# A change to a kernel

A Trainium2 kernel in raw Bass. Each change is traced through the code before it is run; then its result is given, and at the end why.

## The inputs

From the reference program:

~~~python
D_MODEL = 1024
BATCH = 1
SEQ = 512
DEPTH = 2
CHUNK = 64
Q_BLOCK = 128
EPS = 1e-6
ROPE_THETA = 10000.0
CONV_DIM = D_MODEL
CONV_W = 3
SSD_HEADS = 16
SSD_HEAD_DIM = 64
SSD_DIM = SSD_HEADS * SSD_HEAD_DIM
SSD_GROUPS = 2
SSD_STATE = 64
SSD_CONV_W = 4
SSD_CONV_DIM = SSD_DIM + 2 * SSD_GROUPS * SSD_STATE
IN_EVEN = 3 * CONV_DIM + SSD_DIM + SSD_CONV_DIM + SSD_HEADS
MIX_EVEN = CONV_DIM + SSD_DIM
DIFF_HEADS = 8
DIFF_HEAD_DIM = 64
D_FF = 2816
N_EXPERTS = 8
TOP_K = 2
MOE_BLOCK = 128
N_EVEN = (DEPTH + 1) // 2
N_ODD = DEPTH // 2
kernel_name = "hybrid_conv_ssd_diffattn_moe_trunk"
~~~

The reference program's inputs, by name, type and shape:

~~~text
x: float32 [1, 512, 1024]
even_norm_mix: float32 [1, 1024]
even_w_in: float32 [1, 1024, 5392]
even_conv_w: float32 [1, 3, 1024]
ssd_conv_w: float32 [1, 4, 1280]
ssd_conv_b: float32 [1, 1280]
ssd_dt_bias: float32 [1, 16]
ssd_a_log: float32 [1, 16]
ssd_d: float32 [1, 16]
ssd_norm_g: float32 [1, 1024]
even_w_out: float32 [1, 2048, 1024]
even_norm_ffn: float32 [1, 1024]
ffn_w_gate: float32 [1, 1024, 2816]
ffn_w_up: float32 [1, 1024, 2816]
ffn_w_down: float32 [1, 2816, 1024]
odd_norm_mix: float32 [1, 1024]
attn_w_qkv: float32 [1, 1024, 3072]
attn_q_norm: float32 [1, 64]
attn_k_norm: float32 [1, 64]
attn_lambda_q1: float32 [1, 64]
attn_lambda_k1: float32 [1, 64]
attn_lambda_q2: float32 [1, 64]
attn_lambda_k2: float32 [1, 64]
attn_sub_norm: float32 [1, 128]
attn_w_o: float32 [1, 1024, 1024]
odd_norm_ffn: float32 [1, 1024]
moe_w_router: float32 [1, 1024, 8]
moe_w_gate: float32 [1, 8, 1024, 2816]
moe_w_up: float32 [1, 8, 1024, 2816]
moe_w_down: float32 [1, 8, 2816, 1024]
~~~

## The kernel

This version passes the check below. Parts that the changes do not touch are left out, as marked.

~~~python
import math
import numpy as np
import concourse.bass as bass
from concourse import mybir
F32 = mybir.dt.float32
F32R = mybir.dt.float32r
BF16 = mybir.dt.bfloat16
I32 = mybir.dt.int32
U32 = mybir.dt.uint32
ALU = mybir.AluOpType
ACT = mybir.ActivationFunctionType
AX = mybir.AxisListType
P = 128
D = 1024
SEQ = 512
NT = SEQ // P
KD = D // P
EPS = 1e-6
LINE = 1024
INFO = 8
ROW = D + INFO
# ... lines 22 to 37 left out
GROUP = 32
# ... lines 39 to 48 left out
S_CHUNKS = 6
S_RAW = 8
# ... lines 51 to 75 left out
def build_trunk(nc, t, h_slots):
# ... lines 77 to 82 left out
    x_sb, o = place("x_sb", [P, NT, D], F32, 0)
# ... lines 84 to 90 left out
    gain, o = place("gain", [P, D], F32, o)
    htmp, o = place("htmp", [P, D], F32, o)
    ident, o = place("ident", [P, P], F32, o)
    t_incl, o = place("t_incl", [P, P], F32, o)
    t_gt, o = place("t_gt", [P, P], F32, o)
    ones, o = place("ones", [P, P], F32, o)
# ... lines 97 to 99 left out
    scratch = (o + LINE - 1) // LINE * LINE
    xbcT, o = place("xbcT", [P, XBC_TILES, SEQ], F32, scratch)
# ... lines 102 to 118 left out
    w_dt = cbm[:].rearrange("p a (b c) -> p (a b) c", c=GROUP)
    o_xs = scratch + XBC_TILES * SEQ * 4 + NT * D * 4
# ... lines 121 to 124 left out
    x_feat, _ = place("x_feat", [P, KD, SEQ], F32, scratch + XBC_TILES * SEQ * 4)
    root_sb, root_sq = gain[:, 0:SEQ], gain[:, SEQ:2 * SEQ]
    y_gain, _ = place("y_gain", [P, D], F32, scratch)
    htmp3, o2 = place("htmp3", [P, D], F32, scratch + 65536 - D * 4)
    normed = {2: (htmp, htmp3), 3: (htmp, htmp3)}
    ff_hi, o = place("ff_hi", [P, HALF_FT, SEQ], F32R, scratch)
# ... lines 131 to 133 left out
    q_tok, o = place("q_tok", [P, NT, D], F32, scratch)
    k_tok, o = place("k_tok", [P, NT, D], F32, o)
    v_tok, o = place("v_tok", [P, NT, D], F32, o)
    trig, o = place("trig", [P, NT, 2, 32], F32, o)
    rot_c, o = place("rot_c", [P, 2, NT, HD], F32, o)
    rot_s, o = place("rot_s", [P, 2, NT, HD], F32, o)
    att_small, o = place("att_small", [P, 8 * HD], F32, o)
    head_ss, o = place("head_ss", [P, 64], F32, o)
    rot_tmp, rot_sum = htmp[:, 0:SEQ], htmp[:, SEQ:2 * SEQ]
    sq_tmp, _ = place("sq_tmp", [P, SEQ], F32, scratch + 65536 - 4096)
    qT, o = place("qT", [P, KD, SEQ], F32, o_b)
    kT, o = place("kT", [P, KD, SEQ], F32, o)
    probs, o = place("probs", [P, 2, 2, SEQ], F32, scratch)
    diff, o = place("diff", [P, 2, SEQ], F32, o)
    diffT, o = place("diffT", [P, 2, SEQ], F32, o)
    soft, o = place("soft", [P, 4, 8], F32, scratch + 65536)
    mask, _ = place("mask", [P, P + 64], BF16, o)
    o_tok, o = place("o_tok", [P, NT, D], F32, scratch + NT * D * 4)
    h_tok, _ = place("h_tok", [P, NT, ROW], F32, 5 * NT * D * 4 - NT * INFO * 4)
    hT, _ = place("hT", [P, KD, SEQ], F32, 3 * NT * D * 4)
    sq_dump, _ = place("sq_dump", [P, D], F32, scratch)
    ps = nc.alloc_psum_tensor("ps", [P, 8, 512], F32)
    def tile_of(n, j):
        return NT - 1 - j if n == 4 else j
    def flat(ap):
        return ap.bitcast(F32)
    sems = {}
    def sem(name):
        sems[name] = nc.alloc_semaphore(name)
# ... lines 163 to 171 stand in the diff
    feat_hi, feat_lo, diag_made, root_spread = sem("feat_hi"), sem("feat_lo"), sem("diag_made"), sem("root_spread")
    rms_done, h_ready = sem("rms_done"), sem("h_ready")
    turned, hi_ev, lo_ev = sem("turned"), sem("hi_ev"), sem("lo_ev")
    xbc_conv, xbc_silu = sem("xbc_conv"), sem("xbc_silu")
    dt_evac, dt_turned, dt_exp = sem("dt_evac"), sem("dt_turned"), sem("dt_exp")
    dt_made = sem("dt_made")
    z_evac = sem("z_evac")
    sums_done = sem("sums_done")
    cg_evac, cghv_ready, bg_used, ya_hi, ya_lo = (sem("cg_evac"), sem("cghv_ready"), sem("bg_used"),
                                                  sem("ya_hi"), sem("ya_lo"))
    xs_turned, c_apart, seg_done = sem("xs_turned"), sem("c_apart"), sem("seg_done")
    xs_evac, es_ready, seg_exp = sem("xs_evac"), sem("es_ready"), sem("seg_exp")
    spans_ready, xdt_ready, xw_ready = sem("spans_ready"), sem("xdt_ready"), sem("xw_ready")
    mix_ready, ssd_out, state_ready = sem("mix_ready"), sem("ssd_out"), sem("state_ready")
    dx_ready, y_evac, y_sq, y_rms = sem("dx_ready"), sem("y_evac"), sem("y_sq"), sem("y_rms")
    acc_evac, v_evac = sem("acc_evac"), sem("v_evac")
    ff_silu, ff_mul, ff_hi_done, ff_lo_done = sem("ff_silu"), sem("ff_mul"), sem("ff_hi_done"), sem("ff_lo_done")
    lam_exp, qk_sq, qk_rms, qk_ready = sem("lam_exp"), sem("qk_sq"), sem("qk_rms"), sem("qk_ready")
    qk_root = sem("qk_root")
    qkv_done, qk_turned, qk_evac = sem("qkv_done"), sem("qk_turned"), sem("qk_evac")
    scores_done, bias_ready, exp_done, diff_ready = (sem("scores_done"), sem("bias_ready"),
                                                     sem("exp_done"), sem("diff_ready"))
    diff_turned, diffT_ready, heads_out, heads_evac = (sem("diff_turned"), sem("diffT_ready"),
                                                       sem("heads_out"), sem("heads_evac"))
    o_sq, o_rms, o_normed = sem("o_sq"), sem("o_rms"), sem("o_normed")
    tile_sum = sem("tile_sum")
    moe_rms, h_made, h_turned, hT_made = sem("moe_rms"), sem("h_made"), sem("h_turned"), sem("hT_made")
    hT_last, router_ready, lgT_done, lgT_kept = sem("hT_last"), sem("router_ready"), sem("lgT_done"), sem("lgT_kept")
    items = [(pair, i) for half in range(2) for i in range(NT) for pair in range(4 * half, 4 * half + 4)]
# ... lines 201 to 221 left out
    for half in range(2):
# ... lines 223 to 233 left out
    for s, at in enumerate((scratch, scratch + 24576, NT * D * 4 + 24576, NT * D * 4)):
# ... lines 235 to 240 left out
    w_router, o = place("w_router", [P, KD, GROUP], F32, scratch + 57344)
# ... lines 242 to 245 left out
    assert o <= scratch + 65536 - D * 4
    gain_col = cols[:, R_GAIN:R_GAIN + KD]
    routed = sem("routed")
    lgT, _ = place("lgT", [P, SEQ], F32, scratch + 8192)
    moe_ss = rt[:, 0:16]
# ... lines 251 to 260 left out
    def norm_h(dve, tt):
        dve.wait_ge(moe_rms, tt + 1)
        r = moe_ss[:, 4 + tt:5 + tt]
        dve.reciprocal(r, r)
        dve.drain()
        dve.scalar_tensor_tensor(h_tok[:, tt, 0:D], x_sb[:, tt, :], r, gain[:], ALU.mult, ALU.mult).then_inc(h_made, 1)
    block = nc.Block()
    block.__enter__()
    @block.sync
    def _(sp):
        def load_x(tt):
            sp.dma_start(x_sb[:, tt, :], t["x"][0, tt * P:(tt + 1) * P, :]).then_inc(x_in[tt], 16)
        def load_features(j):
            sp.dma_start(x_feat[:, 2 * j:2 * j + 2, :],
                         t["x_features"][2 * j * P:2 * (j + 1) * P, :].rearrange("(k p) n -> p k n", p=P)).then_inc(feat_in[j], 16)
# ... lines 276 to 284 left out
        def load_gain(k):
            sp.wait_ge(h_ready, NT * (k - 1))
            sp.dma_start(gain[:], gains[k][0].partition_broadcast(P)).then_inc(gain_in, 16)
        zero_blocks = range(0, h_slots.shape[0], P)
        for u in range(N_UNITS):
# ... lines 290 to 312 left out
            if u == U_OUT + 3:
                sp.wait_ge(xs_turned, NT)
                sp.dma_start(y_gain[:], gains[1][0].partition_broadcast(P)).then_inc(gain_in, 16)
# ... lines 316 to 329 left out
    @block.tensor
    def _(pe):
# ... lines 332 to 342 left out
        def token_out(g, u0, depth, source, between=None, tiles=range(NT)):
# ... lines 344 to 389 left out
        def turn(n, tt, source):
            pe.wait_ge(h_ready, NT * (n - 1) + tt + 1)
            for half in range(2):
# ... lines 393 to 396 left out
                for j in range(4):
                    c = (4 * half + j) * P
                    mm = pe.transpose(ps[:, bank, j * P:(j + 1) * P], source(tile_of(n, tt))[:, c:c + P], ident[:])
# ... lines 400 to 470 left out
        def turn_qk(n, bank):
            source, pair = (q_tok, k_tok)[n // 8], n % 8
            pe.wait_ge(qk_ready, 4 * (n // 4) + 4)
            for tt in range(NT):
                mm = pe.transpose(ps[:, bank, tt * P:(tt + 1) * P], source[:, tt, pair * P:(pair + 1) * P], ident[:])
# ... lines 476 to 493 left out
        def turn_diff(n):
# ... lines 495 to 500 left out
            for b in range(i + 1):
                mm = pe.transpose(ps[:, 2, b * P:(b + 1) * P], diff[:, n % 2, b * P:(b + 1) * P], ident[:])
# ... lines 503 to 516 left out
        def turn_o(j, half):
# ... lines 518 to 523 left out
            for b in range(4):
                c = (4 * half + b) * P
                mm = pe.transpose(ps[:, turn_bank(j, half), b * P:(b + 1) * P], o_tok[:, j, c:c + P], ident[:])
            mm.then_inc(turned, 1)
        def out_piece(j, i, bank):
# ... lines 529 to 531 left out
            if i == 0 and 0 < j < NT - 1:
                pe.wait_ge(acc_evac, 40 + j)
# ... lines 534 to 546 left out
        def keep_clock(n):
            for _ in range(n):
                pe.matmul(ps[:, 7, 0:P], ones[:], t_incl[:], start=True, stop=True)
# ... lines 550 to 568 left out
        def spread_roots():
            pe.wait_ge(diag_made, 1)
            for tt in range(NT):
                mm = pe.matmul(ps[:, 6, tt * P:(tt + 1) * P], ones[:], root_diag[:, tt, :], start=True, stop=True)
# ... lines 573 to 576 left out
        for k in range(KD):
            g = slice(GROUP * (k % 4), GROUP * (k % 4) + GROUP)
# ... lines 579 to 591 left out
        def running_sums(i, tile):
            if (i, tile) == (3, 2):
# ... lines 594 to 598 left out
                for kind, summed in enumerate((t_incl, t_gt, ones)):
# ... lines 600 to 602 left out
        def ssd_first(c):
# ... lines 604 to 611 left out
            for f in range(KD):
                pe.transpose(ps[:, 4 + f // 4, (f % 4) * P:(f % 4 + 1) * P], xbcT[:, f, ts], ident[:])
            pe.wait_ge(c_apart, c + 1)
            pe.matmul(ps[:, 3, P:3 * P], xbcT[:, KD, ts], cbm[:].rearrange("p g t -> p (g t)"), start=True, stop=True)
            pe.transpose(ps[:, 3, 0:P], xbcT[:, KD, ts], ident[:]).then_inc(xs_turned, 1)
# ... lines 617 to 672 left out
        def turn_two(n, freed):
            pe.wait_ge(acc_evac, freed)
# ... lines 675 to 677 left out
        for half in range(2):
            u0 = U_FF + half * FF_HALF
            if half:
                pe.wait_ge(acc_evac, 12)
            else:
                first_features(2, u0, lambda i: pe.wait_ge(acc_evac, 5 + i))
# ... lines 684 to 688 left out
            if half:
                pe.wait_ge(acc_evac, 16)
# ... lines 691 to 699 left out
        first_two_by_two(3, U_QKV, lambda tt: pe.wait_ge(acc_evac, 21 + tt))
        for g in range(1, 4):
            for half in range(2):
                for i in range(4):
                    for tt in (2 * half, 2 * half + 1):
                        if i == 0:
                            pe.wait_ge(acc_evac, 24 + 4 * (g - 1) + tt + 1)
# ... lines 707 to 712 left out
        def last_keys(n):
            pe.wait_ge(acc_evac, 38 + n % 2 + 1)
# ... lines 715 to 722 left out
        for i in range(4):
            for tt in (0, 1):
                if i == 0:
                    pe.wait_ge(acc_evac, 36 + tt + 1)
# ... lines 727 to 768 left out
        pe.wait_ge(acc_evac, 43)
# ... lines 770 to 779 left out
        def turn_x(tt):
            pe.wait_ge(acc_evac, 45 + tt)
            for half in range(2):
# ... lines 783 to 785 left out
                for j in range(4):
                    c = (4 * half + j) * P
                    mm = pe.transpose(ps[:, 4 + i % 4, j * P:(j + 1) * P], x_sb[:, tt, c:c + P], ident[:])
                mm.then_inc(h_turned, 1)
        def route(tt):
            pe.wait_ge(hT_made, 2 * tt + (2 if tt < NT - 1 else 1))
            for k in range(KD):
                if tt == NT - 1 and k == 4:
                    pe.wait_ge(hT_last, 1)
                g = slice(GROUP * (k % 4), GROUP * (k % 4) + GROUP)
# ... lines 796 to 827 left out
    @block.scalar
    def _(act):
# ... lines 830 to 842 left out
        def root_mean_square(k, tt, dump):
            act.drain()
            act.activation(dump, x_sb[:, tt, :], ACT.Square, accum_out=stat[:, 8 * k + tt:8 * k + tt + 1])
# ... lines 846 to 848 left out
        def turned_high(n, hi, u0, scale=1.0, last_two=None):
# ... lines 850 to 887 left out
        for k in range(KD):
            if k % 2 == 0:
                act.wait_ge(feat_in[k // 2], 16)
# ... lines 891 to 893 left out
        for tt in range(NT):
            act.wait_ge(x_in[tt], 16)
# ... lines 896 to 899 left out
        def silu_xbc(f):
            act.wait_ge(xbc_conv, f + 1)
            act.activation(xbcT[:, f, :], xbc_acc[:, f % 2, :], ACT.Silu).then_inc(xbc_silu, 1)
# ... lines 903 to 905 left out
        for g in range(2):
# ... lines 907 to 910 left out
            for tt in range(NT):
                act.activation(zs[:, tt, 512 * g:512 * g + 512], ps[:, 4 * g + tt, :], ACT.Silu,
# ... lines 913 to 960 left out
        norm_by_tile(1, 2, U_FF, lambda tt: act.wait_ge(acc_evac, 5 + tt))
        for half in range(2):
            u0 = U_FF + half * FF_HALF
            for f in range(HALF_FT):
# ... lines 965 to 968 left out
                act.activation(ff_gate[:, n % 2, :], ps[:, HID_BANK[half] + 2 * (n % 2), :], ACT.Silu).then_inc(ff_silu, 1)
# ... lines 970 to 976 left out
        norm_by_tile(2, 3, U_QKV, lambda tt: act.wait_ge(acc_evac, 21 + tt))
# ... lines 978 to 1071 left out
        def moe_roots(tt):
            act.wait_ge(acc_evac, 45 + tt)
            act.drain()
            act.activation(sq_dump[:], x_sb[:, tt, :], ACT.Square, accum_out=moe_ss[:, tt:tt + 1])
            act.drain()
            act.activation(moe_ss[:, 4 + tt:5 + tt], moe_ss[:, tt:tt + 1], ACT.Sqrt, scale=1.0 / D,
# ... lines 1078 to 1092 left out
    @block.gpsimd
    def _(pool):
# ... lines 1095 to 1110 left out
        pool.memset(ones[:], 1.0)
        pool.memset(ident[:], 0.0)
        pool.drain()
        pool.affine_select(ident[:], ident[:], [[-1, P]], ALU.not_equal, 1.0, base=0, channel_multiplier=1)
        pool.affine_select(t_incl[:], ones[:], [[1, P]], ALU.is_ge, 0.0, base=0, channel_multiplier=-1)
        pool.affine_select(t_gt[:], ones[:], [[-1, P]], ALU.is_gt, 0.0, base=0, channel_multiplier=1)
# ... lines 1117 to 1169 left out
        for half in range(2):
# ... lines 1171 to 1196 left out
    @block.vector
    def _(dve):
# ... lines 1199 to 1206 left out
        def add_tile(g, tt, c0):
            xx = x_sb[:, tt, c0:c0 + 512]
            dve.tensor_tensor(xx, ps[:, 4 * (g % 2) + tt, :], xx, ALU.add).then_inc(acc_evac, 1)
        def norm_tile(k, n, tt):
# ... lines 1211 to 1216 left out
            dve.scalar_tensor_tensor(normed[n][tt % 2][:], x_sb[:, tt, :], r, gain[:], ALU.mult,
                                     ALU.mult).then_inc(h_ready, 1)
        def add_and_norm(k, g, last_unit):
            n = (0, 2, 3)[k]
            dve.wait_ge(gain_in, 16 * n)
# ... lines 1222 to 1238 left out
        def add_to_x(g, last_unit, c0):
            dve.wait_ge(unit_used, last_unit + 1)
            for tt in range(NT):
                xx = x_sb[:, tt, c0:c0 + 512]
                dve.tensor_tensor(xx, ps[:, 4 * (g % 2) + tt, :], xx, ALU.add).then_inc(acc_evac, 1)
# ... lines 1244 to 1258 left out
        for tt in range(NT):
# ... lines 1260 to 1263 left out
            ins = dve.tensor_scalar(root_diag[:, tt, :], ident[:], r, None, ALU.mult)
        ins.then_inc(diag_made, 1)
        dve.reduce_sum(dt_back[:], ident[:].rearrange("p (q r) -> p r q", q=4)[:, 0:SSD_HEADS, :], AX.X)
# ... lines 1267 to 1334 left out
        half = slice(64, P)
        dve.wait_ge(masks_ready, 2)
        dve.reduce_sum(own_head, ident[:].rearrange("p (q r) -> p r q", q=4)[:, 0:SSD_HEADS, :], AX.X)
# ... lines 1338 to 1440 left out
        dve.wait_ge(gain_in, 16)
# ... lines 1442 to 1454 left out
        for half in range(2):
# ... lines 1456 to 1494 left out
        for g in range(4):
            dst, i = (q_tok, k_tok)[g // 2], g // 2
            for tt in range(NT):
# ... lines 1498 to 1508 left out
                dve.tensor_tensor(tmp[:, :, 32:64], bank[:, :, 0:32],
                                  s3[:, 32:64].unsqueeze(1).to_broadcast([P, 8, 32]), ALU.mult).then_inc(acc_evac, 1)
# ... lines 1511 to 1556 left out
        def add_out(j, bank):
# ... lines 1558 to 1561 left out
            xx = x_sb[:, j, 0:512]
            dve.tensor_tensor(xx, ps[:, bank, :], xx, ALU.add).then_inc(acc_evac, 1)
# ... lines 1564 to 1588 left out
        def moe_norm(tt):
            norm_h(dve, tt)
# ... lines 1591 to 1606 left out
        dve.reduce_sum(same_expert, ident[:].rearrange("p (j r) -> p r j", j=4)[:, 0:E, :], AX.X)
        dve.drain()
        dve.tensor_tensor(w_router[:, :, 0:E], w_router[:, :, 0:E], gain_col.unsqueeze(2).to_broadcast([P, KD, E]), ALU.mult
                          ).then_inc(router_ready, 1)
        for tt in (0, 1):
            dve.wait_ge(tile_sum, 10 + tt)
            add_tile(G_WO + 1, tt, 512)
        dve.wait_ge(gain_in, 64)
        dve.wait_ge(lo_done, N_UNITS)
        moe_norm(0)
        moe_norm(1)
        dve.wait_ge(tile_sum, 12)
        add_tile(G_WO + 1, 2, 512)
        keep_logits(0)
        moe_norm(2)
        keep_logits(1)
        best_two(0)
        dve.memset(rt[:, 296:304], 1.0)
        dve.tensor_scalar(rt[:, 632:640], iota_e, -1.0, float(E - 1), ALU.mult, ALU.add)
        dve.wait_ge(unit_used, N_UNITS)
        add_tile(G_WO + 1, 3, 512)
        best_two(1)
        keep_logits(2)
        dve.wait_ge(h_turned, 8)
        dve.tensor_copy(hT[:, 4:KD, 3 * P:4 * P], ps[:, 7, :].rearrange("p (a b) -> p a b", a=4)).then_inc(hT_last, 1)
        keep_logits(3)
        back_logits(2)
        dve.max(best(2), lg(2))
        back_logits(3)
        dve.max(best(3), lg(3))
# ... lines 1637 to 1650 stand in the diff
    xT_next, o = place("xT_next", [P, KD, CAP], F32, o)
    yT, o = place("yT", [P, KD, CAP], F32, o)
    assert o <= 5 * NT * D * 4 - NT * INFO * 4
    sum_rows, o = place("sum_rows", [P, D], F32, 5 * NT * D * 4)
    sum_rows2, o = place("sum_rows2", [P, D], F32, o)
    o = 6 * NT * D * 4
    o_hid = o
    hid, o = place("hid", [P, FT, CAP], F32, o)
    silu_g, o = place("silu_g", [P, 2, CAP], F32, o)
    x_rows, o = place("x_rows", [P, ROW], F32, o)
    x_rows2, o = place("x_rows2", [P, ROW], F32, o)
    y_rows, o = place("y_rows_sb", [P, D], F32, o)
    y_rows2, o = place("y_rows2_sb", [P, D], F32, o)
    assert o <= 8 * NT * D * 4
    first_info, o2 = place("first_info", [P, 2, INFO], F32, soft_end)
    pass_info, o2 = place("pass_info", [P, 4, 2], F32, o2)
    rest_info, o2 = place("rest_info", [P, 4, 2], F32, o2)
    out_rows = out[0]
    last_rows, _ = place("last_rows", [P, D], F32, scratch + 65536 - D * 4)
    last_sums, _ = place("last_sums", [P, D], F32, 5 * NT * D * 4 + 2 * D * 4)
    place_no, o3 = place("place_no", [P, CAP], F32, scratch + 49152)
    pick, _ = place("pick", [P, NT, CAP], F32, o3)
    w_home = (scratch, scratch + 24576, NT * D * 4 + 24576, NT * D * 4)
    s_home = [w_home[i // 3] + 8192 * (i % 3) for i in range(6)] + [0, 8192]
    s_raw = [place(f"s_raw{i}", [P, 2, 1024], F32, s_home[i])[0] for i in range(S_RAW)]
    s_hi = [place(f"s_hi{i}", [P, 1024], F32R, w_home[2 + i // 3] + 8192 * (i % 3))[0] for i in range(S_HL)]
    s_lo = [place(f"s_lo{i}", [P, 1024], F32R, w_home[2 + i // 3] + 8192 * (i % 3) + 4096)[0] for i in range(S_HL)]
    s_silu, o_s = place("s_silu", [P, 2, 512], F32, 4 * NT * D * 4)
    s_hid, o_s = place("s_hid", [P, 2, 512], F32, o_s)
# ... lines 1680 to 1684 left out
    rest_silu, o_s = place("rest_silu", [P, 2, P], F32, o_s)
    rest_hid, o_s = place("rest_hid", [P, P], F32, o_s)
    rest_hidT, o_s = place("rest_hidT", [P, 2, P], F32, o_s)
    assert o_s <= o_hid + (FT + 2) * CAP * 4
    s_x1_lo, _ = place("s_x1_lo", [P, KD, P], F32R, scratch + 65536 - D * 4)
    s_x0_hi, o_s = place("s_x0_hi", [P, KD, P], F32R, 8 * NT * D * 4)
    s_x0_lo, _ = place("s_x0_lo", [P, KD, P], F32R, o_s)
    s_x_hi, s_x_lo = (s_x0_hi, s_x1_hi), (s_x0_lo, s_x1_lo)
    def cut(lo, n):
        return rt[:, lo:lo + n]
    table_spare, logits, tops = cut(8, 4), cut(16, 32), cut(48, 32)
    chosen, onehot = cut(80, 8), cut(96, 64)
    sel, rank, cnt = cut(160, 32), cut(192, 32), cut(224, 8)
    more, end, first_more = cut(232, 8), cut(240, 8), cut(248, 8)
    slot_f, gate, iota_e, iota_w, ones8 = cut(256, 8), cut(264, 8), cut(272, 8), cut(280, 16), cut(296, 8)
    key, sorted_key = cut(304, 8), cut(312, 8)
    work, gdiff = cut(320, 64), cut(384, 12)
    pass_e, pos = cut(400, 8), cut(416, 8)
    width_e, base_e, delta_e, over = cut(424, 8), cut(432, 8), cut(440, 8), cut(600, 32)
    steps, first_e, back_no = cut(448, 128), cut(88, 8), cut(632, 8)
    swap, keep, top_g, mine = cut(576, 4), cut(580, 4), cut(584, 8), cut(592, 4)
    slot_i, extra_i = idx[:, 0:8], idx[:, 16:17]
    token_f, part_no, extra_no, lower = cut(396, 4), cut(596, 1), cut(597, 1), cut(598, 1)
    gate_diff, gate_exp, sel_made, ranked = sem("gate_diff"), sem("gate_exp"), sem("sel_made"), sem("ranked")
    routing, scattered = sem("routing"), sem("scattered")
    ORDER_MADE, EXTRAS_MADE, SLOTS_MADE = 1, 2, 3
    rows_got, pool_step = sem("rows_got"), sem("pool_step")
    x_turned, x_copied, xT_made = sem("x_turned"), sem("x_copied"), sem("xT_made")
    tile_done, silu_done, hid_made = sem("tile_done"), sem("silu_done"), sem("hid_made")
    down_done, acc_read = sem("down_done"), sem("acc_read")
    y_turned, y_copied = sem("y_turned"), sem("y_copied")
    first_in, info_got = sem("first_in"), sem("info_got")
# ... lines 1717 to 1727 stand in the diff
    def infos_through(w):
        return 2 * min(w, RESTS) + max(0, w - RESTS)
    def sums_through(w):
        return 2 * min(w, RESTS) + max(0, min(w, E - 1) - RESTS)
    def small_x_turned(t):
        return 2 * WIDE + 1 + t + min(t, 1)
    def main_uses(s):
        return (WIDE * ROUNDS - s + WSLOTS - 1) // WSLOTS
    def extra_uses(s):
        return (ROUNDS - s + WSLOTS - 1) // WSLOTS
    def chunk_units(r):
        return 4 if r < S_CHUNKS - 1 else FT % 4
    def gate_unit(t, r):
        return t * S_UNITS + sum(2 * chunk_units(q) + (chunk_units(q - 1) if q else 0) for q in range(r))
    def up_unit(t, r):
        return gate_unit(t, r) + chunk_units(r)
# ... lines 1744 to 1750 stand in the diff
    def turned_bank(t, r):
        return 6 if t == 0 else 6 + r % 2
    def same_banks(t, r):
        return (t == 0 and r > 0) or (t == 1 and r <= 2)
    def wait_low(eng, u):
        eng.wait_ge(s_low, u + 1)
    def low_part(eng, u):
        eng.wait_ge(s_high, u + 1)
        return eng.tensor_tensor(s_lo[u % S_HL][:], s_raw[u // 2 % S_RAW][:, u % 2, :], s_hi[u % S_HL][:].bitcast(F32),
                                 ALU.subtract)
    def n_extra(eng):
        return eng.value_load(extra_i[0:1, :], min_val=0, max_val=EXTRA)
    @block.sync
    def _(sp):
        def load_rows(w):
            sp.dma_start(x_rows[:], h_slots[bass.ds(w * CAP, P), :]).then_inc(rows_got, 16)
            sp.dma_start(x_rows2[0:CAP2, :], h_slots[bass.ds(w * CAP + P, CAP2), :]).then_inc(rows_got, 16)
        def load_small_rows(w):
            sp.dma_start(x_rows[:], h_slots[w * CAP:w * CAP + P, :]).then_inc(rows_got, 16)
        def load_small(t):
            w = WIDE + t
            e = sp.value_load(pass_t[0:1, 0, w:w + 1], min_val=0, max_val=E - 1)
            w_gate, w_up, w_down = t_moe
            def load(u, src, n):
                q = u // 2
                if q in (0, 3):
                    sp.wait_ge(down_done, WIDE * ROUNDS - 3 + q // 3)
                if q == 6:
                    sp.wait_ge(out_begun, 16 * NT)
                if q >= S_RAW and 2 * (q - S_RAW) < S_UNITS:
                    sp.wait_ge(s_used, chunk_end(2 * (q - S_RAW)))
                elif q >= S_RAW:
                    wait_low(sp, 2 * (q - S_RAW) + 1)
                sp.dma_start(s_raw[q % S_RAW][:].rearrange("p a (b n) -> p (a b) n", n=n),
                             src.rearrange("(k p) n -> p k n", p=P)).then_inc(s_in[q % S_RAW], 16)
            for r in range(S_CHUNKS):
                c = slice(512 * r, min(512 * r + 512, FT * P))
                for u0, weight in ((gate_unit(t, r), w_gate), (up_unit(t, r), w_up)):
                    if r < S_CHUNKS - 1:
# ... lines 1790 to 1793 left out
                for q in ((r - 1,) if 1 <= r < S_CHUNKS - 1 else (r - 1, r) if r else ()):
                    for i in range(0, chunk_units(q), 2):
                        b = 4 * q + i
                        load(down_unit(t, q) + i, w_down[e, b * P:(b + 2) * P, :], D)
# ... lines 1798 to 1802 left out
        for w in range(WIDE):
            e = sp.value_load(pass_t[0:1, 0, w:w + 1], min_val=0, max_val=E - 1)
            for r in range(ROUNDS):
# ... lines 1806 to 1822 left out
                if w == 1 and r < NT:
                    if r == 0:
                        sp.wait_ge(acc_evac, 48)
                    sp.dma_start(out_rows[r * P:(r + 1) * P, :], x_sb[:, r, :]).then_inc(out_begun, 16)
# ... lines 1827 to 1830 left out
        with sp.Fori(0, EXTRA) as x:
            with sp.If(x < n):
# ... lines 1833 to 1836 left out
                sp.wait_ge(s_used, SMALL * S_UNITS)
# ... lines 1838 to 1843 left out
    @block.tensor
    def _(pe):
        def keep_clock(n, bank):
            for _ in range(n):
                pe.matmul(ps[:, bank, :], ident[:], x_sb[:, 0, 0:512], start=True, stop=True)
        keep_clock(2, 1)
        pe.wait_ge(sel_made, 1)
        pe.matmul(ps[:, 7, 64:96], ones[:], sel, start=True, stop=True)
        pe.matmul(ps[:, 7, 0:32], t_incl[:], sel, start=True, stop=False, skip_group_check=True)
        for u in range(1, NT):
            mm = pe.matmul(ps[:, 7, 8 * u:32], ones[:], sel[:, 0:32 - 8 * u], start=False, stop=(u == NT - 1),
# ... lines 1855 to 1857 left out
        pe.wait_ge(h_made, NT)
        for bank in range(3):
            for tt in range(NT):
                if bank == 0:
                    pe.wait_ge(picks_made, tt + 1)
                for k in range(3 * bank, min(3 * bank + 3, KD)):
                    mm = pe.matmul(ps[:, bank, (k % 3) * CAP:(k % 3) * CAP + FREE], h_tok[:, tt, k * P:(k + 1) * P],
# ... lines 1865 to 1868 left out
        def turn_x_main():
            for k in range(KD):
                mm = pe.transpose(ps[:, 6 + k // 4, (k % 4) * P:(k % 4 + 1) * P], x_rows[:, k * P:(k + 1) * P],
                                  ident[:])
            mm.then_inc(x_turned, 1)
        def turn_x_rest(bank=6):
            for k in range(KD):
                mm = pe.transpose(ps[:, bank, k * CAP2:(k + 1) * CAP2], x_rows2[0:CAP2, k * P:(k + 1) * P],
                                  ident[0:CAP2, 0:CAP2])
            mm.then_inc(x_turned, 1)
        def turn_y(lo, n, bank=6):
            for k in range(KD):
                mm = pe.transpose(ps[0:n, bank + k // 4, (k % 4) * P:(k % 4 + 1) * P], yT[:, k, lo:lo + n], ident[:])
            mm.then_inc(y_turned, 1)
        def hidden_tile(f, bank, s, width, first=False):
# ... lines 1884 to 1942 left out
        def small_pass(t):
            xh, xl = s_x_hi[t % 2], s_x_lo[t % 2]
            def products(out, sh, sl, u, cut, first, last):
                wh, wl = s_hi[u % S_HL][:, cut], s_lo[u % S_HL][:, cut]
                pe.matmul(out, sh, wh, start=first, stop=False, skip_group_check=True)
                pe.matmul(out, sh, wl, start=False, stop=False, skip_group_check=True)
                return pe.matmul(out, sl, wh, start=False, stop=last, skip_group_check=True)
            def rest_hidden(u0, r, half):
                n = 512 if r < S_CHUNKS - 1 else 256
                for i in range(chunk_units(r)):
                    for j in range(1024 // n):
                        k = 1024 // n * i + j
                        for c in range(n // P):
                            mm = pe.matmul(ps[GROUP * c:GROUP * c + GROUP, (3, 7)[half], 0:P], xT_rest[:, k, :],
                                           s_raw[(u0 + i) // 2 % S_RAW][:, i % 2, n * j + P * c:n * j + P * c + P],
                                           start=(k == 0), stop=(k == KD - 1), skip_group_check=True)
                return mm
            def rest_down(u0, r):
                for f in range(chunk_units(r)):
                    for c in range(4):
                        mm = pe.matmul(ps[GROUP * c:GROUP * c + GROUP, 2, 0:256],
                                       rest_hidT[:, r % 2, GROUP * f:GROUP * f + GROUP],
                                       s_raw[(u0 + f) // 2 % S_RAW][:, f % 2, 256 * c:256 * c + 256],
                                       start=(r == 0 and f == 0), stop=(4 * r + f == FT - 1), skip_group_check=True)
                return mm
            def hidden_cols(u0, r, bank, half, then=None):
                n = 512 if r < S_CHUNKS - 1 else 256
                per = 1024 // n
                for i in range(chunk_units(r)):
                    wait_low(pe, u0 + i)
                    for j in range(per):
# ... lines 1974 to 1981 stand in the diff
            def turn_hidden(r):
                g = t * S_CHUNKS + r
                pe.wait_ge(s_hid_made, g + 1)
                if g >= 2:
                    pe.wait_ge(s_hid_low, g - 1)
                if r == 2 or r == 3:
                    pe.wait_ge(s_x_low, 2 * min(t + 2, SMALL))
                if t == 0:
                    m = GROUP * chunk_units(r)
                    pe.transpose(ps[:, 3, 2 * P:2 * P + m], rest_hid[0:m, :], ident[0:m, 0:m])
                for b in range(chunk_units(r)):
                    mm = pe.transpose(ps[:, turned_bank(t, r), b * P:(b + 1) * P], s_hid[:, r % 2, b * P:(b + 1) * P], ident[:])
                mm.then_inc(s_hid_turned, 1)
            def down_rows(r, then=None):
                g = t * S_CHUNKS + r
                pe.wait_ge(s_hid_low, g + 1)
                u0 = down_unit(t, r)
                for i in range(chunk_units(r)):
                    wait_low(pe, u0 + i)
                    c = slice(i * P, (i + 1) * P)
                    for h in range(2):
                        mm = products(ps[:, h, :], s_hid_hi[:, r % 2, c], s_hid_lo[:, r % 2, c], u0 + i,
                                      slice(512 * h, 512 * h + 512), r == 0 and i == 0, 4 * r + i == FT - 1)
                    if t == 0 and i == chunk_units(r) - 1:
                        mm = rest_down(u0, r)
                    mm.then_inc(s_used, 1)
                    if then and i == 1:
                        then()
            pe.wait_ge(s_x_low, 2 * t + 2)
            if t == 0:
                pe.wait_ge(x_copied, 2 * WIDE + 1)
            for r in range(S_CHUNKS):
                g = t * S_CHUNKS + r
# ... lines 2015 to 2021 left out
                hidden_cols(gate_unit(t, r), r, gate_bank, 0, (lambda: turn_hidden(r - 1)) if r else None)
# ... lines 2023 to 2029 left out
                hidden_cols(up_unit(t, r), r, up_bank, 1)
# ... lines 2031 to 2035 left out
                if r == 2 and 0 < t < SMALL - 1:
                    pe.wait_ge(rows_got, 32 * WIDE + 16 * (t + 1))
                    pe.wait_ge(s_hid_low, g)
# ... lines 2039 to 2042 left out
                if r >= 1:
                    down_rows(r - 1, (lambda: turn_hidden(r)) if r == S_CHUNKS - 1 else None)
# ... lines 2045 to 2048 left out
            down_rows(S_CHUNKS - 1)
# ... lines 2050 to 2080 left out
    @block.scalar
    def _(act):
        act.wait_ge(gate_diff, 1)
        act.activation(gdiff[:, 4:8], gdiff[:, 0:4], ACT.Exp).then_inc(gate_exp, 1)
        act.activation(table_spare, gdiff[:, 0:4], ACT.Silu)
        for b in range(2):
            act.wait_ge(picked, b + 1)
            act.activation(xT[:, 3 * b:3 * b + 3, :], ps[:, b, 0:3 * CAP].rearrange("p (a b) -> p a b", a=3),
                           ACT.Copy).then_inc(xT_started, 1)
        def gate_act(f, bank):
            act.activation(silu_g[:, f % 2, :], ps[:, bank, 0:CAP], ACT.Silu).then_inc(silu_done, 1)
        def copy_y(dst, rows, gates, bank=6):
            for h in range(2):
                ins = act.activation(dst[0:rows, 512 * h:512 * h + 512], ps[0:rows, bank + h, :], ACT.Copy,
                                     scale=gates[0:rows, :])
            ins.then_inc(y_copied, 1)
        def copy_wide_main(w, bank=6):
            act.wait_ge(y_turned, 2 * w + 1)
            act.wait_ge(info_got, infos_through(w + 1))
            if w >= 1:
                act.wait_ge(sums_made, 2 * w - 1)
            copy_y(y_rows, P, pass_info[:, w % 3, 1:2], bank)
        def copy_wide_rest(w, bank=6):
            act.wait_ge(y_turned, 2 * w + 2)
            if w >= 1:
                act.wait_ge(sums_made, 2 * w)
            copy_y(y_rows2, CAP2, rest_info[:, w % 3, 1:2], bank)
        def small_x_high(t):
            act.wait_ge(x_turned, small_x_turned(t))
            for h in range(2):
                act.activation(s_x_hi[t % 2][:, 4 * h:4 * h + 4, :], ps[:, 6 + h, :].rearrange("p (a b) -> p a b", a=4),
                               ACT.Copy).then_inc(s_x_high, 1)
        made = [0]
        def high_parts(upto):
# ... lines 2115 to 2121 stand in the diff
                    act.wait_ge(s_used, u - S_HL + 1)
                act.activation(s_hi[u % S_HL][:], s_raw[q % S_RAW][:, u % 2, :], ACT.Copy).then_inc(s_high, 1)
                made[0] += 1
        def small_pass(t):
            def hidden_high(r):
                g = t * S_CHUNKS + r
                n = chunk_units(r) * P
                act.wait_ge(s_hid_turned, g + 1)
                if t == 0:
                    m = GROUP * chunk_units(r)
                    act.activation(rest_hidT[:, r % 2, 0:m], ps[:, 3, 2 * P:2 * P + m], ACT.Copy)
                act.activation(s_hid_hi[:, r % 2, 0:n], ps[:, turned_bank(t, r), 0:n], ACT.Copy).then_inc(s_hid_high, 1)
            for r in range(S_CHUNKS):
                g = t * S_CHUNKS + r
                n = 512 if r < S_CHUNKS - 1 else 256
                high_parts(up_unit(t, r) - 1 + S_AHEAD)
                if r == 0 and t >= 1:
                    small_y_copy(t - 1, y_rows)
                if r >= 1:
                    hidden_high(r - 1)
# ... lines 2142 to 2154 stand in the diff
                    copy_wide_main(WIDE - 1, 0)
                if r == 2 and 0 < t < SMALL - 1:
                    small_x_high(t + 1)
                if r == S_CHUNKS - 1:
                    high_parts(down_unit(t, r - 1) + S_AHEAD)
                    hidden_high(r)
                if r >= 1:
                    high_parts(down_unit(t, r - 1) + chunk_units(r - 1) - 1 + S_AHEAD)
                if t == 0 and r == 2:
                    small_x_high(1)
        def rest_y_copy():
            act.wait_ge(info_got, infos_through(RESTS))
            act.wait_ge(sums_made, 2 * WIDE)
            for c in range(4):
                ins = act.activation(y_rows2[0:GROUP, 256 * c:256 * c + 256], ps[GROUP * c:GROUP * c + GROUP, 2, 0:256],
                                     ACT.Copy)
            ins.then_inc(y_copied, 1)
            act.wait_ge(y_copied, 2 * WIDE + 1)
            act.activation(y_rows2[0:CAP2, :], y_rows2[0:CAP2, :], ACT.Copy, scale=rest_info[0:CAP2, WIDE % 3, 1:2]
                           ).then_inc(y_copied, 1)
        def small_y_copy(t, dst):
            w = WIDE + t
            act.wait_ge(s_used, (t + 1) * S_UNITS)
            act.wait_ge(info_got, infos_through(w + 1))
            if w < E - 1:
                act.wait_ge(sums_made, sums_through(w))
            for h in range(2):
                act.activation(dst[:, 512 * h:512 * h + 512], ps[:, h, :], ACT.Copy,
                               scale=pass_info[:, w % 3, 1:2]).then_inc(s_y_copied, 1)
# ... lines 2184 to 2213 left out
    @block.gpsimd
    def _(pool):
# ... lines 2216 to 2219 left out
        for j in range(2 * NT):
            pool.indirect_dma_start(h_slots, bass.IndirectOffsetOnAxis(ap=slot_i[:, j:j + 1], axis=0),
                                    h_tok[:, j % NT, :], None).then_inc(scattered, 16)
# ... lines 2223 to 2280 left out
    @block.vector
    def _(dve):
# ... lines 2283 to 2290 left out
        norm_h(dve, NT - 1)
# ... lines 2292 to 2318 left out
        dve.tensor_tensor(gdiff[:, 0:4], gdiff[:, 0:4], moe_ss[:, 4:8], ALU.mult).then_inc(gate_diff, 1)
# ... lines 2320 to 2404 left out
        dve.memset(h_tok[:, :, D:ROW], 0.0)
        dve.drain()
        for c, v in enumerate((token_f, gate[:, 4:8])):
            dve.tensor_copy(h_tok[:, :, D + c], v)
        dve.tensor_tensor(h_tok[:, :, D + 2], gate[:, 0:4], gate[:, 4:8], ALU.subtract)
        dve.tensor_copy(h_tok[:, :, D + 3], chosen[:, 0:4])
# ... lines 2411 to 2434 left out
        def copy_x_rest(dst, bank=6):
# ... lines 2436 to 2444 left out
                dve.tensor_tensor(s_x_lo[t % 2][:, 4 * h:4 * h + 4, :], ps[:, 6 + h, :].rearrange("p (a b) -> p a b", a=4),
                                  s_x_hi[t % 2][:, 4 * h:4 * h + 4, :].bitcast(F32), ALU.subtract).then_inc(s_x_low, 1)
        made = [0]
        def low_parts(upto):
            while made[0] <= min(upto, SMALL * S_UNITS - 1):
                u = made[0]
                low_part(dve, u).then_inc(s_low, 1)
                made[0] += 1
        def small_pass(t):
            def hidden_low(r):
                g = t * S_CHUNKS + r
                n = chunk_units(r) * P
                dve.wait_ge(s_hid_high, g + 1)
                dve.tensor_tensor(s_hid_lo[:, r % 2, 0:n], ps[:, turned_bank(t, r), 0:n], s_hid_hi[:, r % 2, 0:n].bitcast(F32),
                                  ALU.subtract).then_inc(s_hid_low, 1)
            for r in range(S_CHUNKS):
                g = t * S_CHUNKS + r
                n = 512 if r < S_CHUNKS - 1 else 256
                if t == 0 and r == 0:
                    low_parts(2)
                    dve.wait_ge(down_done, WIDE * ROUNDS)
                    copy_acc()
                low_parts(up_unit(t, r) - 1 + S_AHEAD)
                if r >= 1:
                    hidden_low(r - 1)
                low_parts(up_unit(t, r) + chunk_units(r) - 1 + S_AHEAD)
                dve.wait_ge(s_used, up_unit(t, r) + chunk_units(r))
                dve.wait_ge(s_silu_done, g + 1)
                if g >= 2:
# ... lines 2474 to 2479 stand in the diff
                if r == 2 and 0 < t < SMALL - 1:
                    small_x_low(t + 1)
                    main_info(WIDE + t + 1)
                if r == S_CHUNKS - 1:
                    low_parts(down_unit(t, r - 1) + S_AHEAD)
                    hidden_low(r)
                if r >= 1:
                    low_parts(down_unit(t, r - 1) + chunk_units(r - 1) - 1 + S_AHEAD)
                if t == 0 and r == 2:
                    small_x_low(1)
                    main_info(WIDE + 1)
        def add_last_rows():
            dve.wait_ge(last_got, 16)
            for h in range(2):
                dve.wait_ge(s_y_copied, 2 * (SMALL - 1) + h + 1)
                c = slice(512 * h, 512 * h + 512)
                dve.tensor_tensor(last_sums[:, c], last_rows[:, c], last_sums[:, c], ALU.add).then_inc(last_made, 1)
        for w in range(WIDE):
            for f in range(FT):
                g = w * FT + f
                dve.wait_ge(silu_done, g + 1)
                weigh_up(f, 3 + g % 3)
                if f == 14 and w + 1 < WIDE:
                    dve.wait_ge(x_turned, w * 2 + 3)
                    copy_x_main(xT_next)
                    if w == 0:
                        dve.wait_ge(first_in, 32)
                        read_info(pass_info, 0, first_info[:, 0, :], P, 0)
                        read_info(rest_info, 0, first_info[:, 1, :], CAP2, P)
# ... lines 2509 to 2548 left out
    block.__exit__(None, None, None)
# ... lines 2550 to 2583 left out
~~~

## The check

Each version is built for the chip and then run in the instruction-level simulator with its race detector on. The run must end, and the outputs must be finite and agree with the reference within bounds. A version can fail by a data race, a semaphore race, a deadlock, NaN or inf, wrong values, a read of memory that it has not written, or a refusal by the build. The simulator fills memory that was never written with NaN and refuses most reads of bytes that still belong to an earlier tile.

## Change 1, to the kernel above

~~~diff
--- before.py
+++ after.py
@@ -163,9 +163,9 @@
         return sems[name]
     unit_in = [sem(f"unit_in{i}") for i in range(RAW_SLOTS)]
     hi_done, lo_done, unit_used = sem("hi_done"), sem("lo_done"), sem("unit_used")
-    x_in = [sem(f"x_in{i}") for i in range(NT)]
+    landed = [sem(f"landed{i}") for i in range(S_RAW)]
+    x_in, feat_in = landed[0:NT], landed[NT:S_RAW]
     cols_in, small_in, gain_in = sem("cols_in"), sem("small_in"), sem("gain_in")
-    feat_in = [sem(f"feat_in{i}") for i in range(KD // 2)]
     att_in = sem("att_in")
     masks_ready, pads_ready = sem("masks_ready"), sem("pads_ready")
     slots_zeroed = sem("slots_zeroed")
@@ -1637,14 +1637,14 @@
         dve.max_index(top_i[:, 2, :], best(2), lg(2))
         dve.drain()
         dve.max_index(top_i[:, 3, :], best(3), lg(3))
-    return dict(block=block, acc_evac=acc_evac, soft_end=scratch + 65536 + 1024, h_tok=h_tok, h_made=h_made, norm_h=norm_h, moe_ss=moe_ss, scratch=scratch, x_sb=x_sb, sem=sem, place=place, ps=ps, gain=gain, gain_in=gain_in, ident=ident, ones=ones,
+    return dict(block=block, acc_evac=acc_evac, soft_end=scratch + 65536 + 1024, h_tok=h_tok, h_made=h_made, norm_h=norm_h, moe_ss=moe_ss, s_in=landed, scratch=scratch, x_sb=x_sb, sem=sem, place=place, ps=ps, gain=gain, gain_in=gain_in, ident=ident, ones=ones,
                 t_incl=t_incl, stat=stat, w_slots=w_slots, gate_in=gate_in, up_in=up_in, down_in=down_in,
                 rt=rt, idx=idx, top_i=top_i, pass_t=pass_t, load_expert_hidden=load_expert_hidden,
                 load_expert_down=load_expert_down,
                 t_moe=(t["moe_w_gate"][0], t["moe_w_up"][0], t["moe_w_down"][0]))
 def build_experts(nc, out, h_slots, acc_evac, soft_end, x_sb, sem, place, ps, gain, gain_in, ident, ones, t_incl, stat,
                   w_slots, gate_in, up_in, down_in, rt, idx, top_i, pass_t, load_expert_hidden, load_expert_down,
-                  block, h_tok, h_made, norm_h, moe_ss, scratch, t_moe):
+                  block, h_tok, h_made, norm_h, moe_ss, s_in, scratch, t_moe):
     CAP2 = CAP - P
     o = 4 * NT * D * 4
     xT, o = place("xT", [P, KD, CAP], F32, o)
@@ -1717,11 +1717,10 @@
     out_begun, sums_got, sums_made, sums_stored = sem("out_begun"), sem("sums_got"), sem("sums_made"), sem("sums_stored")
     places_ready, picks_made, picked = sem("places_ready"), sem("picks_made"), sem("picked")
     xT_started = sem("xT_started")
-    s_in = [sem(f"s_in{i}") for i in range(S_RAW)]
     s_high, s_low, s_used = sem("s_high"), sem("s_low"), sem("s_used")
     s_x_high, s_x_low = sem("s_x_high"), sem("s_x_low")
     s_silu_done, s_hid_made, s_hid_turned = sem("s_silu_done"), sem("s_hid_made"), sem("s_hid_turned")
-    s_hid_high, s_hid_low = sem("s_hid_high"), sem("s_hid_low")
+    s_hid_high, s_hid_low, rest_silu_done = sem("s_hid_high"), sem("s_hid_low"), sem("rest_silu_done")
     s_y_copied, last_got, last_made = sem("s_y_copied"), sem("last_got"), sem("last_made")
     def rows_through(w):
         return 32 * min(w, RESTS) + 16 * max(0, w - RESTS)
@@ -1744,7 +1743,7 @@
     def down_unit(t, r):
         return up_unit(t, r + 1) + chunk_units(r + 1) if r + 1 < S_CHUNKS else (t + 1) * S_UNITS - chunk_units(r)
     def chunk_end(u):
-        ends = [f(0, r) + chunk_units(r) for r in range(S_CHUNKS) for f in (gate_unit, up_unit, down_unit)]
+        ends = [f(0, r) + chunk_units(r) for r in range(S_CHUNKS) for f in (up_unit, down_unit)]
         return min(e for e in ends if e > u)
     def chunk_banks(t, r):
         return (4, 5) if t == 0 or r % 2 == 0 or (t, r) == (1, 1) else (2, 3)
@@ -1974,8 +1973,11 @@
                         k = per * i + j
                         mm = products(ps[:, bank, 0:n], xh[:, k, :], xl[:, k, :], u0 + i, slice(n * j, n * j + n),
                                       k == 0, k == KD - 1)
-                    if t == 0 and i == chunk_units(r) - 1:
-                        mm = rest_hidden(u0, r, half)
+                    if t == 0 and half and i == chunk_units(r) - 1:
+                        if r:
+                            pe.wait_ge(rest_silu_done, r)
+                        rest_hidden(gate_unit(t, r), r, 0)
+                        mm = rest_hidden(u0, r, 1)
                     mm.then_inc(s_used, 1)
                     if then and i == (chunk_units(r) - 1 if t == 0 else min(2, chunk_units(r) - 1)):
                         then()
@@ -2115,7 +2117,7 @@
             while made[0] <= min(upto, SMALL * S_UNITS - 1):
                 u = made[0]
                 q = u // 2
-                act.wait_ge(s_in[q % S_RAW], 16 * (q // S_RAW + 1))
+                act.wait_ge(s_in[q % S_RAW], 16 * (q // S_RAW + 2))
                 if u in (0, 3):
                     act.wait_ge(down_done, WIDE * ROUNDS - 1 + u // 3)
                 if u >= S_HL:
@@ -2142,13 +2144,14 @@
                 act.wait_ge(s_used, up_unit(t, r))
                 if g >= 2:
                     act.wait_ge(s_hid_made, g - 1)
-                if t == 0:
-                    m = GROUP * chunk_units(r)
-                    act.activation(rest_silu[0:m, r % 2, :], ps[0:m, 3, 0:P], ACT.Silu)
                 act.activation(s_silu[:, r % 2, 0:n], ps[:, chunk_banks(t, r)[0], 0:n], ACT.Silu).then_inc(s_silu_done, 1)
                 if t == 0 and r == 1:
                     copy_wide_rest(WIDE - 1, 0)
                 high_parts(up_unit(t, r) + chunk_units(r) - 1 + S_AHEAD)
+                if t == 0:
+                    m = GROUP * chunk_units(r)
+                    act.wait_ge(s_used, up_unit(t, r) + chunk_units(r))
+                    act.activation(rest_silu[0:m, r % 2, :], ps[0:m, 3, 0:P], ACT.Silu).then_inc(rest_silu_done, 1)
                 if t == 1 and r == 1:
                     rest_y_copy()
                 if t == 0 and r == 0:
@@ -2474,6 +2477,7 @@
                     dve.wait_ge(s_hid_turned, g - 1)
                 if t == 0:
                     m = GROUP * chunk_units(r)
+                    dve.wait_ge(rest_silu_done, r + 1)
                     dve.tensor_tensor(rest_hid[0:m, :], ps[0:m, 7, 0:P], rest_silu[0:m, r % 2, :], ALU.mult)
                 dve.tensor_tensor(s_hid[:, r % 2, 0:n], ps[:, chunk_banks(t, r)[1], 0:n], s_silu[:, r % 2, 0:n], ALU.mult
                                   ).then_inc(s_hid_made, 1)
~~~

### Trace

1. The hunks, in order.
 - Semaphores: eight `landed[i]` replace `x_in[0..3]` and `feat_in[0..3]`. They return as `s_in` through the dict and the signature, and the eight separate `s_in` semaphores go. `rest_silu_done` is new.
 - `chunk_end`: the gate chunk ends leave the list.
 - PE `hidden_cols`, t == 0: gate rest products (PSUM bank 3, columns 0:128) move from the end of the gate chunk to the end of the up chunk, beside the up rest products (bank 7). A wait on `rest_silu_done` is added when r > 0.
 - Scalar: the `s_in` threshold gains 16. The rest Silu moves after the wait for the whole up chunk and increments `rest_silu_done`.
 - Vector: waits `rest_silu_done >= r + 1` before making `rest_hid`.

2. Shared semaphores: can the new threshold be met too early? `x_in[tt]` and `feat_in[j]` each show one load of +16. NT = 4, so `landed[0:4]` and `landed[4:8]` cover all eight, each with base 16. Slot 0 needs 32 for q = 0, and q = 8 needs 16*(1+2) = 48. The old waits for 16 belong to the inputs that feed the whole first phase. The first small load follows `down_done` waits in the expert phase, so the input waits precede the new increments. For reuse, q = 8 waits for `s_used`, which follows the conversion of q = 0. The count closes.

3. Raw lifetime. FT = 22 (D_FF/128), so r = 0..4 have 4 units and r = 5 has 2. At t = 0 the units are: gate0 0-3, up0 4-7, gate1 8-11, up1 12-15, down0 16-19, gate2 20-23, up2 24-27, down1 28-31. Later come gate5 56-57, up5 58-59, down4 60-63, down5 64-65. Load q = 8 overwrites units 0 and 1, and `chunk_end(0)` is now 8 instead of 4. That is the increment after both rest products of r = 0. Unit 20 gives 28, unit 56 gives 60, unit 64 gives 66. The delayed gate reads are protected.

4. Does that longer hold deadlock? Reaching `s_used` 8 needs q 0..3 only. Reaching 16 needs q 4..7, already allowed. q = 12 waits for 16, and its units 24-25 belong to up2. The deepest call before the new r = 1 wait is `high_parts(15 + S_AHEAD)`. The `s_hi` homes, two regions of three, fit six slots; with S_HL = 6 and a lookahead of at most 6 it reaches unit 21, q = 10, which waits `chunk_end(4)` = 8. At r = 5, `high_parts(59 + S_AHEAD)` reaches 65, q = 32, whose slot frees at `chunk_end(48)` = 52. The definition of S_AHEAD is left out, but within that bound no cycle appears.

5. The new handshake. For r = 0, PE has no `rest_silu_done` wait and raises `s_used` to 8. Scalar passes `s_used >= 8`, runs Silu on bank 3 and raises the semaphore to 1. Vector passes `>= 1`, and `s_hid_made` becomes 1. At r = 1 PE waits for 1, at r = 5 for 5. Vector waits for 6 at r = 5, produced after `s_used >= 60`. No circular wait. The Silu read of one chunk is thereby ordered before the next overwrite of bank 3, columns 0:128.

6. SBUF operands. `rest_silu[r % 2]` is written by Scalar after `s_hid_made >= g - 1` and read by Vector after the matching increment. `rest_hid` is rewritten after `hidden_low(r - 1)`, which waits for `s_hid_high`, itself after the transpose. Legal engines and memories throughout: Scalar and Vector read PSUM, PE writes it.

7. Bank 3 has a second occupant. `turn_hidden` does `pe.transpose(ps[:, 3, 2 * P:2 * P + m], ...)`, and Scalar's `hidden_high` reads `ps[:, 3, 2 * P:2 * P + m]`. The columns are disjoint from 0:128, yet the bank is the same. The Trainium skill's "PSUM — Partial Sum Buffer" says a TensorE write and a ScalarE read in one bank and quadrant collide even at disjoint columns. What orders `hidden_high(r - 1)` before the moved gate products of r?

8. Old order at r = 5: gate products in bank 3, then `turn_hidden(4)` writes bank 3 and signals. Scalar does `hidden_high(4)`, then Silu of columns 0:128. The next PE bank 3 write is `turn_hidden(5)`, which waits for `s_hid_made >= 6`, made after Vector's `hidden_low(4)`, hence after `s_hid_high >= 5`. That closed.

9. New order at r = 5: units 56-57 end with `then()`, so `turn_hidden(4)` writes bank 3. PE goes on to units 58-59, then waits `rest_silu_done >= 5` and writes bank 3 with `rest_hidden(gate_unit(0, 5), 5, 0)`. The fifth increment comes in Scalar's iteration r = 4, before `hidden_high(4)` in iteration 5. That semaphore does not order the read.

10. Could `wait_low(pe, 59)` order it indirectly? Scalar at r = 5 runs `high_parts(up_unit - 1 + S_AHEAD)`, that is up to 57 + S_AHEAD, before `hidden_high(4)`. With a lookahead of 2 or more, unit 59 is converted before that read. Vector likewise runs `low_parts(57 + S_AHEAD)` before `hidden_low(4)`. Both counts can stand past unit 59 while the Scalar read of bank 3 is pending. `turn_hidden(4)` waits only for `s_hid_made >= 5` and `s_hid_low >= 3`, neither covering `hidden_high(4)`.

11. A middle trip, r = 1: unit 15 is covered by `high_parts(11 + S_AHEAD)` when S_AHEAD is at least 4, giving the same gap against `hidden_high(0)`. With 3, unit 15 is converted after `hidden_high(0)` and the gap closes for four-unit chunks, but not for r = 5. The lines between the two `hidden_cols` calls are left out; a wait there on `s_hid_high` or `s_hid_low` would close it. The old order did not need one for bank 3, and the hunk adds none.

12. Bank 7: PE's up rest product at r follows `turn_hidden(r - 1)`, which waits for `s_hid_made >= r`, after Vector's bank 7 read. Banks 4 and 5 keep their order. Only bank 3 stays open.

13. Ranking: shared counts, raw slots and the handshake close. The bank 3 overlap between Scalar's `hidden_high(r - 1)` and PE's moved gate rest products has no printed ordering, most clearly at r = 5. The forecast is a data race of the PSUM bank kind, with reserve for an unseen wait before the up chunk.

Verdict before the run: it fails with a data race (chance of passing: 36 in 100).

### Result

The version failed with a data race.

~~~text
PsumBankConflict: PSUM bank conflict (core 0): PE WRITE(ps) and the earlier Activation READ(ps) both use PSUM bank 3, partitions 0-31, and nothing orders them: the earlier instruction is Activation instruction #665 and engine PE is only synchronized with Activation instructions through #663.
Prior Instruction I-16720 : ACT Activation wait:S[s_hid_turned]>=1 out=[dt.float32@rest_hidT_9002_set:[[256, 128], [1, 128]]] in=[dt.float32@ps_set+1792:[[4096, 128], [1, 128]], 0, 1, 0] func=ActivationFunctionType.Copy 
Current Instruction I-13191 :  PE Matmult wait:S[rest_silu_done]>=1 out=[dt.float32@ps_set+1536:[[4096, 32], [1, 128]]] in=[dt.float32@s_raw4_8978_set:[[2048, 128], [1, 128]], dt.float32@xT_rest_8996_set:[[256, 128], [1, 32]]] start_tensor_calc=True stop_tensor_calc=False tile_size=(128, 32) tile_position=(0, 0) 
~~~

## Trying a fix

Steps 7 and 11 found this: at r = 1, Activation #665 is the `rest_hidT` copy in `hidden_high(0)` (1792 = 1536 + 2 * P); PE's gate rest matmul waits `rest_silu_done` 1, covering #663 only. PE needs `s_hid_high >= r`, raised after that copy.

~~~diff
--- before.py
+++ after.py
@@ -1977,4 +1977,5 @@
                         if r:
                             pe.wait_ge(rest_silu_done, r)
+                            pe.wait_ge(s_hid_high, r)
                         rest_hidden(gate_unit(t, r), r, 0)
                         mm = rest_hidden(u0, r, 1)
~~~

At t = 0 the r-th increment of `s_hid_high` ends `hidden_high(r - 1)`, so its bank 3 read precedes the moved matmuls for every r from 1 to 5. Scalar reaches that call before its wait for the whole up chunk, and `turn_hidden(r - 1)` was issued in the gate chunk, so no cycle appears. The lookahead stays within loads already released if S_AHEAD is at most 6. Left-out waits are the remaining risk. Chance of passing: 87 in 100.

The patched version passed the check.

The run confirms that the added wait cures the fault; it was not run on a chip. `s_hid_high` is raised by the second copy of `hidden_high(r - 1)`, which reads bank 6, so PE also waits for a copy that this fault does not involve. "covering #663 only" misattributes the number: `copy_y` and four conversions follow the `rest_silu_done` Silu before #665, so #663 comes later, likely through `wait_low`. `rest_silu_done` >= r is now implied by `s_hid_high` >= r on PE; Vector still needs its own wait.

## Why change 1 failed

The deciding rule is from the Trainium skill's "PSUM — Partial Sum Buffer": PE and Scalar must not use one bank and quadrant at once, even at disjoint columns. Before the change, the gate products of r preceded `turn_hidden(r - 1)`, and those of r + 1 came after `down_rows(r - 1)`, whose wait on `s_hid_low` follows `s_hid_high`. By that page an overlap on a chip raises `PSUM_COLLISION` and may corrupt the read (not run).

The trace in hindsight. The trace's forecast was right, and steps 7, 9, 10 and 11 decided it. Step 9 worked the case at r = 5, while the message names r = 1, which step 11 left conditional on S_AHEAD. The message settles that the gap is open at r = 1, so by step 11 the lookahead is at least 4, though its value is left out. Steps 4, 10 and 11 rested on that left-out value, and step 4 also on S_HL = 6. Step 11 doubted the lines between the two `hidden_cols` calls: no wait there closes the gap. The trace named no second fault, and the patched version passes with the shared `landed` counts and the `chunk_end` change intact.

To carry over. When a PE write to PSUM is moved, look for a wait that covers every access by another engine to the same bank and quadrant that it must now follow, whatever the columns. A semaphore raised before that access does not cover it.
